# A change to a kernel

A Trainium2 kernel in Tile for eight cores. Each change is traced through the code before it is run; then its result is given, and at the end why.

## The inputs

From the reference program:

~~~python
D_MODEL = 2048
BATCH = 1
SEQ = 256
DEPTH = 1
MIX_WIDTH = D_MODEL
POOL_WIDTH = MIX_WIDTH // 2
RWKV_WIDTH = MIX_WIDTH - POOL_WIDTH
POOL_WINDOWS = (2, 4, 8, 16)
N_POOL_GROUPS = len(POOL_WINDOWS)
POOL_GROUP = POOL_WIDTH // N_POOL_GROUPS
HEAD_SIZE = 64
N_RWKV_HEADS = RWKV_WIDTH // HEAD_SIZE
D_DECAY_LORA = 64
D_AAA_LORA = 64
D_MV_LORA = 32
D_GATE_LORA = 160
D_FF = 4 * D_MODEL
D_PLE = 256
NORM_EPS = 1e-6
GN_EPS = 64e-5
SHIFT_WIDTH = 3 * RWKV_WIDTH + D_DECAY_LORA + D_AAA_LORA + D_GATE_LORA
IN_WIDTH = POOL_WIDTH + SHIFT_WIDTH
kernel_name = "hymba_pool_rwkv7_hybrid"
_drawn_inputs = setup_float32
def setup_float32(seed: int = 0) -> dict:
    key = jax.random.key(0)
    ks = iter(jax.random.split(key, 40))
    f32 = jnp.float32
    def nrm(shape, scale):
        return jax.random.normal(next(ks), shape, f32) * scale
    def unif(shape, lo, hi):
        return jax.random.uniform(next(ks), shape, f32, minval=lo, maxval=hi)
    L, Lm1, D, R = DEPTH, DEPTH - 1, D_MODEL, RWKV_WIDTH
    return {
        "x": nrm((BATCH, SEQ, D), 1.0),
        "p": nrm((DEPTH, BATCH, SEQ, D_PLE), 1.0),
        "attn_norm": 1.0 + nrm((L, D), 0.02),
        "w_in": nrm((L, D, IN_WIDTH), D ** -0.5),
        "mu_shift": unif((L, SHIFT_WIDTH), 0.0, 1.0),
        "w_vres_dn": nrm((Lm1, D, D_MV_LORA), D ** -0.5),
        "mu_vres": unif((Lm1, D_MV_LORA), 0.0, 1.0),
        "v0": nrm((Lm1, R), 0.5),
        "v_up": nrm((Lm1, D_MV_LORA, R), D_MV_LORA ** -0.5),
        "pool_w": nrm((L, N_POOL_GROUPS, POOL_GROUP, POOL_GROUP), POOL_GROUP ** -0.5),
        "pool_scale": 0.5 + nrm((L, POOL_WIDTH), 0.1),
        "w0": unif((L, R), -4.0, 1.0),
        "w_up": nrm((L, D_DECAY_LORA, R), D_DECAY_LORA ** -0.5),
        "a0": nrm((L, R), 0.3),
        "a_up": nrm((L, D_AAA_LORA, R), D_AAA_LORA ** -0.5),
        "g_up": nrm((L, D_GATE_LORA, R), D_GATE_LORA ** -0.5),
        "k_k": 0.85 + nrm((L, R), 0.05),
        "k_a": 1.0 + nrm((L, R), 0.05),
        "r_k": nrm((L, N_RWKV_HEADS, HEAD_SIZE), 0.1),
        "gn_g": 1.0 + nrm((L, R), 0.02),
        "gn_b": nrm((L, R), 0.02),
        "w_out": nrm((L, MIX_WIDTH, D), MIX_WIDTH ** -0.5),
        "mlp_norm": 1.0 + nrm((L, D), 0.02),
        "w_ffn_up": nrm((L, D, D_FF), D ** -0.5),
        "w_ffn_down": nrm((L, D_FF, D), D_FF ** -0.5),
        "ple_norm": 1.0 + nrm((L, D), 0.02),
        "w_ple_gate": nrm((L, D, D), D ** -0.5),
        "w_ple_proj": nrm((L, D_PLE, D), D_PLE ** -0.5),
        "final_norm": 1.0 + nrm((D,), 0.02),
    }
def setup_float32(seed=0):
    import zlib
    import numpy as np
    out = dict(_drawn_inputs(seed))
    spreads = {}
    factors = {'attn_norm': 3.654,
     'k_k': 47.686,
     'k_a': 2.773,
     'gn_g': 155.484,
     'gn_b': 165.842,
     'mlp_norm': 10.407,
     'ple_norm': 200.0,
     'final_norm': 20.332,
     'p': 8.0,
     'pool_scale': 6.216,
     'w_ple_gate': 8.0,
     'w_ple_proj': 8.0}
    for name, (base, spread) in spreads.items():
        noise = np.random.default_rng([zlib.crc32(name.encode()), seed]).standard_normal(out[name].shape)
        drawn = base * np.exp(spread * noise) if base else spread * noise
        out[name] = __import__('jax').numpy.asarray(drawn.astype(out[name].dtype))
    for name, factor in factors.items():
        out[name] = (out[name] * factor).astype(out[name].dtype)
    return out
def setup_inputs():
    return {k: jnp.asarray(v).astype(jnp.bfloat16) for k, v in setup_float32(0).items()}
~~~

## The kernel

This version passes the check below. Parts that the changes do not touch are left out, as marked.

~~~python
import math
import ml_dtypes
import numpy as np
import concourse.bass as bass
from concourse import mybir
ALL = ("core_a", "core_b", "hbm")
AF = mybir.ActivationFunctionType
OP = mybir.AluOpType
BF = mybir.dt.bfloat16
F32 = mybir.dt.float32
def input_shard_spec():
    spec = {
# ... lines 13 to 26 left out
def _masks():
    t = np.arange(64)
    row, col = t[:, None], t[None, :]
# ... lines 30 to 43 left out
def _const_pack():
    ms = _masks()
    ident = np.eye(128, dtype=np.float32)
# ... lines 47 to 67 left out
def kernel(tc, ins, outs):
# ... lines 69 to 71 left out
    with tc.sbuf_pool(name="sb", bufs=1) as sb, tc.psum_pool(name="pp", bufs=1) as pp:
        cnt = [0]
        def T(shape, dt=BF, name=None, tag=None):
            cnt[0] += 1
            if name is None and tuple(shape)[1:] == (256,) and dt == F32:
                return sb.tile(shape, dt, name=f"t{cnt[0]}", tag="tf", bufs=7)
            if name is None and tuple(shape) == (128, 4, 64) and dt == BF:
                return sb.tile(shape, dt, name=f"t{cnt[0]}", tag="m4", bufs=16)
            if name is None and tuple(shape) == (128, 4, 128) and dt == F32:
                return sb.tile(shape, dt, name=f"t{cnt[0]}", tag="rl", bufs=2)
            if tag is not None:
                return sb.tile(shape, dt, name=name, tag=tag, bufs=1)
            return sb.tile(shape, dt, name=name or f"t{cnt[0]}")
        def PS(dt=F32):
            cnt[0] += 1
            t = pp.tile([128, 512], F32, name=f"ps{cnt[0]}", tag="ps", bufs=7)
            return t[:] if dt == F32 else t[:].bitcast(BF)
        V, A, PE = nc.vector, nc.scalar, nc.tensor
        lall = T([36, 8, 256], name="lall")
        poolall = T([128, 8, 256], name="poolall")
        rwall = [T([128, 8, 128], name=f"rwall{h}") for h in range(2)]
        finall = [T([128, 8, 257], name=f"finall{h}") for h in range(2)]
# ... lines 94 to 97 left out
        dall = [[xTv[:, h, j].rearrange("p (r t) -> p r t", r=8) for j in range(2)] for h in range(2)]
        x2w = T([128, 2, 16, 128], name="x2w")
        x2all = [[x2w[:, h, 8 * j:8 * j + 8, :] for j in range(2)] for h in range(2)]
# ... lines 101 to 103 left out
        with tc.collective(replica_groups=G8, shared_outs=[s[:] for s in shared], sems=20) as cc, tc.manual_schedule():
            semi = [0]
            def send(dst, src, pat="R p f -> S p R f", kind="repeat"):
                i = semi[0]
                semi[0] += 1
                inc = cc.remote_dma_broadcast_einops(dst, src, remote_sem=cc.sems[i], **{kind: pat})
                cc.wait_inc(cc.sems[i], inc, acquire=[dst])
# ... lines 111 to 113 left out
            GP = nc.gpsimd
            xs = T([128, 4, 2, 512], name="xs", tag="xs")
# ... lines 116 to 123 left out
            svA, svB, svC = (T([32, 128], name=f"sv{i}") for i in range(3))
            for t in (svA, svB, svC):
                GP.memset(t[:], 0.0)
            lw = T([36, 10, 128], name="lw")
# ... lines 128 to 167 left out
            wo = T([128, 16, 256], name="wo", tag="wo2")
# ... lines 169 to 185 left out
            ident = cst[:, 0:128]
# ... lines 187 to 190 left out
            ones = cst[:, 418:546]
            mk = {n: cst[:, 546 + 64 * i:610 + 64 * i] for i, n in enumerate(_MN)}
            def mb(n, k=2):
                return mk[n].unsqueeze(1).to_broadcast([128, k, 64])
# ... lines 195 to 197 left out
            def keepwarm(n):
                for _ in range(n):
                    PE.matmul(wps[:], lhsT=zer[:], rhs=zer[:].unsqueeze(1).to_broadcast([128, 4, 128]), start=True, stop=True)
# ... lines 201 to 208 left out
            halfs = T([128, 1], name="halfs")
            V.memset(halfs[:], 0.5)
            zcs = {}
# ... lines 212 to 214 left out
            def rsq(out, ssq, scale, eps, n, k=1):
                m = T([n, k], F32)
                V.tensor_scalar(m[:], ssq, scale, eps, OP.mult, OP.add)
                GP.tensor_tensor(out, m[:], nhalf[0:n, 0:k], OP.pow)
# ... lines 219 to 226 left out
            A.activation(dum[:], nhalf[0:1, 0:1], AF.Tanh)
            sso = T([128, 1], F32, name="sso")
            A.activation(warm[:], xown[:], AF.Square, accum_out=sso[:])
            zl_p = PS()
            def zl_mm(q):
                for kt in range(4 * q, 4 * q + 4):
                    PE.matmul(zl_p[0:36, 0:256], lhsT=wl[:, kt, :], rhs=xT[:, kt, :], start=kt == 0, stop=kt == 15)
            rown = T([128, 1], F32, name="rown")
            for q in range(4):
                tp = PS(BF).rearrange("p (k t) -> p k t", k=4)
                for k in range(4):
                    for a in range(2):
                        PE.transpose(tp[:, k, a * 128:(a + 1) * 128], xs[:, q, a, k * 128:(k + 1) * 128], ident)
                if q == 1:
                    so_p = PS()
                    PE.matmul(so_p[:, 0:1], lhsT=blkf[:], rhs=sso[:], start=True, stop=True)
                    rsq(rown[:], so_p[:, 0:1], 1.0 / 2048, 1e-6, 128)
                    send(rall[:], rown[:])
                for k in range(4):
                    kt = q * 4 + k
                    if k < (4, 2, 2, 2)[q]:
                        V.tensor_scalar(xT[:, kt, :], tp[:, k, :], an[:, kt:kt + 1], None, OP.mult)
                    else:
                        A.activation(xT[:, kt, :], tp[:, k, :], AF.Copy, scale=an[:, kt:kt + 1])
                if q == 3:
                    V.tensor_copy(identf[:], ident)
# ... lines 253 to 263 stand in the diff
                return scs[id(sv)][0:p, o + j:o + j + 1]
            zl_s = T([36, 256], F32, name="zl_s")
            A.activation(zl_s[:], zl_p[0:36, 0:256], AF.Copy)
            rhs = T([128, 8, 32], F32, name="rhs")
            V.tensor_tensor(rhs[:], rall[:].to_broadcast([128, 8, 32]), tm.unsqueeze(1).to_broadcast([128, 8, 32]), OP.mult)
            keepwarm(1)
            rb_p = PS()
            PE.matmul(rb_p[:, 0:256], lhsT=onesf[:], rhs=rhs[:].rearrange("p r t -> p (r t)"), start=True, stop=True)
# ... lines 272 to 277 stand in the diff
            def shift(nm, zp, n, mucol, outs_, deng, rbv=None):
                zc = zcs[nm]
                V.tensor_tensor(zc[:, 1:257], zp[0:n, 0:256], rb[0:n, :] if rbv is None else rbv, OP.mult)
                df = T([n, 256], F32)
                deng.tensor_tensor(df[:], zc[:, 0:256], zc[:, 1:257], OP.subtract)
                for o in outs_:
                    V.scalar_tensor_tensor(o, df[:], mucol, zc[:, 1:257], OP.mult, OP.add)
            zl = T([36, 256], F32, name="zl")
            shift("l", zl_s, 36, col("mul", 0, 36), [zl[:]], V, rb_p[0:36, 0:256])
            tl = T([36, 256], F32)
            A.activation(tl[:], zl[:], AF.Tanh, scale=lco[:, 3:4])
# ... lines 289 to 291 left out
            V.scalar_tensor_tensor(ls[:], tl[:], lco[:, 2:3], al[:], OP.mult, OP.add)
            send(lall[:], ls[:])
# ... lines 294 to 299 left out
            SY.dma_start(out=lw[:, 6:10, :], in_=gup[16:160, :].rearrange("(i p) c -> p i c", p=36))
            wvd(1)
            addrow(SY, svC, "rk", ins["r_k"][0].rearrange("h j -> (h j)").unsqueeze(0))
            wpd(0)
            addrow(SY, svC, "gg", ins["gn_g"][:])
# ... lines 305 to 309 left out
            pw = T([128, 2, 128], name="pw")
            SY.dma_start(out=pw[:], in_=ins["pool_w"][0, 0].rearrange("(k p) d -> p k d", p=128))
            pm_d = nc.inline_tensor(_pool_mats(), name="pm_d")
            pm = T([128, 2, 256], name="pm", tag="pm")
            SY.dma_start(out=pm[:], in_=pm_d[bass.ds(psy // 2, 1)].rearrange("a (k p) t -> p (a k) t", p=128))
            addrow(SY, svC, "mn", ins["mlp_norm"][0].rearrange("(j p) -> j p", p=128), 2)
            wod(0)
            addrow(SY, svC, "pn", ins["ple_norm"][0].rearrange("(j p) -> j p", p=128), 2)
            wod(1)
            xo = T([128, 2, 256], name="xo", tag="xo")
            SY.dma_start(out=xo[:], in_=x[0, :, bass.ds(psy * 256, 256)].rearrange("(a p) c -> p a c", p=128))
            wod(2)
            wod(3)
            wj = T([128, 2, 256], name="wj")
            SY.dma_start(out=wj[:], in_=ins["w_ple_proj"][0].rearrange("(k p) c -> p k c", p=128))
            pt = T([128, 2, 256], name="pt")
            SY.dma_start(out=pt[:], in_=ins["p"][0, 0].rearrange("(a p) c -> p a c", p=128))
# ... lines 327 to 333 left out
            k_p = PS()
            zmm(ws["k"], 128, k_p)
            k_ = T([128, 256], F32, name="k_")
            shift("k", k_p, 128, col("muk"), [k_[:]], V)
            kks = T([128, 256], name="kks", tag="kks")
            A.activation(kks[:], k_[:], AF.Square, scale=col("kk"))
            kk0 = T([128, 256], F32)
# ... lines 341 to 347 stand in the diff
            ua_p = PS()
            lora([(0, 0), (1, 1)], ua_p, 0)
            lora([(2, 1), (3, 2), (4, 3)], ua_p, 256)
# ... lines 351 to 373 stand in the diff
            HS = (slice(0, 64), slice(64, 128))
            e5 = -0.5 * math.exp(-0.5)
            def F128(dt=F32):
                cnt[0] += 1
                return sb.tile([128, 128], dt, name=f"f{cnt[0]}", tag="f128", bufs=8)
            def M2(n=2, name=None, dt=BF):
# ... lines 380 to 383 left out
            def c2(ap):
                return ap.rearrange("p (c s) -> p c s", c=2)
            def PS3(n):
                return PS()[:, 0:64 * n].rearrange("p (c s) -> p c s", c=n)
            def mm4(out, lhsT, rhs, extra=()):
                for c in range(2):
                    for h in HS:
                        prs = [(lhsT, rhs), *extra]
                        for n, (l, r) in enumerate(prs):
                            PE.matmul(out(c)[h], lhsT=l(c)[h], rhs=r(c)[h], start=n == 0, stop=n == len(prs) - 1)
# ... lines 394 to 396 left out
            vz = []
            def vmm(kt):
                if kt == 0:
                    vz.append(PS())
                PE.matmul(vz[0][:, 0:256], lhsT=gate_v[:, kt, :], rhs=xT[:, kt, :], start=kt == 0, stop=kt == 15)
# ... lines 402 to 404 left out
            zpt, dT = zdt[:, 0], zdt[:, 1]
            rstd = T([128, 2], F32, name="rstd")
            qz = [None, None]
            def qmm(a, kt):
# ... lines 409 to 411 left out
                if kt == 15:
                    A.activation(zpt[:, a, :], qz[a][:, 0:256], AF.Copy, scale=rstd[:, a:a + 1])
# ... lines 414 to 417 left out
            def fill(n):
                for _ in range(n):
                    if nfill[0] < len(fillers):
                        fillers[nfill[0]]()
                        nfill[0] += 1
            wk = T([128, 8, 256], F32, name="wk", tag="xs")
            L, Ep, En, Ea, ta, km, r_, v_ = (wk[:, i, :] for i in range(8))
            at, rt, bt, kt_ = ([M2(2, f"{n}{h}") for h in range(2)] for n in ("at", "rt", "bt", "kt"))
            rtf, ktf, MrkT = ([M2(2, f"{n}{h}", F32) for h in range(2)] for n in ("rtf", "ktf", "MrkT"))
            A1, A1T, O32, O32T, O64, IM, IMT = ([None, None] for _ in range(7))
            MakT, MrbT, pa_, X, Z = ([None, None] for _ in range(5))
            Fs = T([128, 3], F32, name="Fs")
            F = T([128, 3], F32, name="F")
            L3 = L.rearrange("p (c s) -> p c s", c=4)
            tws = [F128(), F128()]
            for h in range(2):
                A.activation(tws[h][:], ua_p[:, 128 * h:128 * h + 128], AF.Tanh, bias=hw0[:], scale=0.5)
            for h in range(2):
                A.activation(ta[:, H2[h]], ua_p[:, 256 + 128 * h:384 + 128 * h], AF.Tanh, bias=ha0[:], scale=0.5)
            Lcs, lds = [F128(), F128()], [F128(), F128()]
            def ldecay(h):
# ... lines 439 to 496 stand in the diff
                A.activation(km1[:], ta[:, sl], AF.Identity, scale=hka[:], bias=omka[:])
                GP.tensor_tensor(km[:, sl], km1[:], k_[:, sl], OP.mult)
                GP.tensor_tensor(ktf[h][:], c2(km[:, sl]), c2(En[:, sl]), OP.mult)
                GP.tensor_copy(kt_[h][:], ktf[h][:])
                A.activation(Ep[:, sl], Lcs[h][:], AF.Exp)
            i64 = lambda c: mk["i64"]
            def pair(lx, rx, lz, rz, ex=None, ez=None, nf=0):
# ... lines 504 to 506 left out
                V.tensor_copy(Xo[:], px)
                mm4(ch(pz), ch(lz), ch(rz), extra=[(i64, ch(ez))] if ez is not None else ())
                A.activation(Zo[:], pz, AF.Copy)
                fill(nf)
                return Xo, Zo
# ... lines 512 to 533 stand in the diff
            for h in range(2):
                pK = PS3(2)
                mm4(ch(pK), ch(kt_[h]), ch(at[h]))
                MakT[h] = M2()
# ... lines 538 to 553 stand in the diff
                tk_p = PS(BF)[:, 0:384].rearrange("p (m c s) -> p m c s", m=3, c=2)
                for m, src in enumerate((bt[h], kt_[h], at[h])):
                    for c in range(2):
                        for hh in HS:
                            PE.transpose(tk_p[hh, m, c, :], src[hh, c, :], ident[hh, hh])
                A.activation(vbk[h][:, 0:2], tk_p[:, 0:2], AF.Copy)
                A.activation(WA[h][:, :, 1, :], tk_p[:, 2], AF.Copy)
            T2, T1 = [None, None], [None, None]
            for h in range(2):
                T2[h], T1[h] = pair(O32T[h], X[h], O32[h], Z[h], nf=2)
            for h in range(2):
                vt_p = PS3(2)
                vh = c2(v_[:, H2[h]])
                for c in range(2):
                    for hh in HS:
                        PE.transpose(vt_p[hh, c, :], vh[hh, c, :], identf[hh, hh])
                V.tensor_copy(vtf[h][:], vt_p)
                A.activation(vbk[h][:, 2], vt_p, AF.Copy)
            Bt = [lambda c, h=h: vbk[h][:, 0, c, :] for h in range(2)]
            Kt = [lambda c, h=h: vbk[h][:, 1, c, :] for h in range(2)]
            Vt = [lambda c, h=h: vbk[h][:, 2, c, :] for h in range(2)]
            for h in range(2):
                X[h], Z[h] = pair(Z[h], T2[h], X[h], T1[h], X[h], Z[h], nf=1)
            for h in range(2):
# ... lines 578 to 583 stand in the diff
            T64, Z64 = [None, None], [None, None]
            for h in range(2):
                pT1 = PS3(2)
                mm4(ch(pT1), ch(O64[h]), ch(Z[h]))
# ... lines 588 to 593 stand in the diff
                mm4(lambda c: pR[:, 2 + c, :], ch(ktf[h]), ch(rtf[h]))
                MrbT[h] = M2()
                V.tensor_tensor(MrbT[h][:], pR[:, 0:2, :], mb("ui"), OP.mult)
                V.tensor_tensor(MrkT[h][:], pR[:, 2:4, :], mb("ui"), OP.mult)
            for h in range(2):
                pZ = PS3(2)
                mm4(ch(pZ), ch(X[h]), ch(T64[h]), extra=[(i64, ch(Z[h]))])
# ... lines 601 to 606 stand in the diff
            for h in range(2):
                pU = PS()[:, 0:256].rearrange("p (c x s) -> p c x s", c=2, x=2)
                mm4(lambda c: pU[:, c, :, :], ch(Z64[h]), lambda c: WA[h][:, c, :, :])
                Uv[h], Ua[h] = M2(), M2()
                V.tensor_copy(Ua[h][:], pU[:, :, 1, :])
                A.activation(Uv[h][:], pU[:, :, 0, :], AF.Copy)
                fill(2)
            for h in range(2):
# ... lines 615 to 618 left out
                V.tensor_tensor(PT[h][:], pP[:, 0:2, :], mb("i64"), OP.add)
                V.tensor_tensor(RT[h][:], pP[:, 2:4, :], rtf[h][:], OP.add)
                fill(1)
            mixs = [T([128, 128], name=f"mix{h}") for h in range(2)]
            mv = T([128, 4, 2], F32, name="mv")
# ... lines 624 to 630 stand in the diff
                s_p = PS()
                for hh in HS:
                    prs = [(Bt[h](i), Uv[h][:, i, :]), (Kt[h](i), Vt[h](i))] + ([(PT[h][:, i, :], S[:])] if S is not None else [])
# ... lines 634 to 640 stand in the diff
                S = Ss[c]
                y_p = PS()
                for hh in HS:
                    prs = [(MrkT[h][:, i, :], vtf[h][:, i, :]), (MrbT[h][:, i, :], Uv[h][:, i, :])] + ([(RT[h][:, i, :], S[:])] if S is not None else [])
                    for n, (l, r) in enumerate(prs):
                        PE.matmul(y_p[hh, 0:64], lhsT=l[hh], rhs=r[hh], start=n == 0, stop=n == len(prs) - 1)
                V.bn_stats(st[:, c, :], y_p[:, 0:64])
                V.bn_aggr(mv[:, c, :], st[:, c, :])
                ys.append(y_p)
            yns, rss = [None] * 2, [None] * 2
            def gn_rs(hf):
                rss[hf] = T([128, 2], F32, name=f"rs{hf}")
                rsq(rss[hf][:], mv[:, 2 * hf:2 * hf + 2, 1], 1.0, 64e-5, 128, 2)
            def mixout(hf):
# ... lines 655 to 657 left out
                yt_p = PS()
                for i in range(2):
                    V.tensor_scalar(yn[:, i, :], ys[c + i][:, 0:64], mv[:, c + i, 0:1], rs[:, i:i + 1], OP.subtract, OP.mult)
                    for hh in HS:
                        PE.transpose(yt_p[hh, i * 64:(i + 1) * 64], yn[hh, i, :], identf[hh, hh])
                my = F128()
# ... lines 664 to 704 stand in the diff
            for hf in range(2):
                tsl = slice(hf * 128, hf * 128 + 128)
                ops = []
                for j in range(2):
                    o_p = PS()
                    ops.append(o_p)
                    for R in range(8):
                        PE.matmul(o_p[:, 0:128], lhsT=wo[:, 8 + R, j * 128:(j + 1) * 128], rhs=rwall[hf][:, R, :], start=R == 0, stop=R == 7)
                    V.scalar_tensor_tensor(x1g[hf][:, j, :], o_p[:, 0:128], col("mn", j), xom[:, j, tsl], OP.mult, OP.add)
                send(x1all[hf], x1g[hf][:].rearrange("p j t -> p (j t)"))
                for j in range(2):
                    V.tensor_tensor(x1[:, j, tsl], ops[j][:, 0:128], xoT[:, j, tsl], OP.add)
                A.activation(sq1[:, :, tsl], x1[:, :, tsl], AF.Square)
            wd = T([128, 8, 2048], name="wd")
            GP.tensor_copy(wd[0:1, 0:1, 0:1], x1g[1][0:1, 1:2, 0:1])
            for cb in range(8):
                SY.dma_start(out=wd[:, :, cb * 256:cb * 256 + 256],
                             in_=ins["w_ffn_down"][0, :, cb * 256:cb * 256 + 256].rearrange("(k p) c -> p k c", p=128))
            wg = T([128, 16, 256], name="wg", tag="wp")
            for hf in range(4):
                SY.dma_start(out=wg[:, hf * 4:hf * 4 + 4, :], in_=ins["w_ple_gate"][0, hf * 512:(hf + 1) * 512, :].rearrange("(k p) c -> p k c", p=128))
            def ssq1_a():
                s1_p = PS()
                for j in range(2):
                    PE.matmul(s1_p[0:1, 0:256], lhsT=ones[:, 0:1], rhs=sq1[:, j, :], start=j == 0, stop=j == 1)
                s1 = T([1, 256], F32)
                A.activation(s1[:], s1_p[0:1, 0:256], AF.Copy)
                send(sq1all[:], s1[:], "R p f -> S (R p) f")
            r2b = T([128, 256], F32, name="r2b")
            def ssq1_b():
                s1b_p = PS()
# ... lines 736 to 741 stand in the diff
            hfs = []
            for hf in range(2):
                hT = hTw[:, hf]
                for f4 in range(2):
                    u_p = PS().rearrange("p (f t) -> p f t", f=4)
                    for f in range(4):
                        ft = f4 * 4 + f
                        for kt in range(16):
                            PE.matmul(u_p[:, f, :], lhsT=wu[:, kt, ft * 128:(ft + 1) * 128],
                                      rhs=x1all[hf][:, kt // 2, (kt % 2) * 128:(kt % 2) * 128 + 128], start=kt == 0, stop=kt == 15)
                    rl = T([128, 4, 128], F32)
                    A.activation(rl[:], u_p, AF.Relu)
                    V.tensor_tensor(hT[:, f4 * 4:f4 * 4 + 4, :], rl[:], rl[:], OP.mult)
                hfs.append(hT)
# ... lines 756 to 841 stand in the diff
~~~

## The check

Each version is built for the chip and then run in the instruction-level simulator with its race detector on. The run must end, and the outputs must be finite and agree with the reference within bounds. A version can fail by a data race, a semaphore race, a deadlock, NaN or inf, wrong values, a read of memory that it has not written, or a refusal by the build. The simulator fills memory that was never written with NaN and refuses most reads of bytes that still belong to an earlier tile. Tile gives a tile its slot at its first write; tiles of one tag take their slots in the order in which the code first writes them, while other ready work may be reordered; a deadlock over slots is found when the kernel is built.

## Change 1, to the kernel above

~~~diff
--- before.py
+++ after.py
@@ -253,11 +253,14 @@
             for q in range(4):
                 zl_mm(q)
             scs = {}
-            def unpack(sv, name):
+            def unpack(sv, name, act=False):
                 sv_p = PS(BF)
                 PE.transpose(sv_p[:, 0:32], sv[:], ident[0:32, 0:32])
                 sc = T([128, 32], F32, name=name)
-                V.tensor_copy(sc[:], sv_p[:, 0:32])
+                if act:
+                    A.activation(sc[:], sv_p[:, 0:32], AF.Copy)
+                else:
+                    V.tensor_copy(sc[:], sv_p[:, 0:32])
                 scs[id(sv)] = sc
             def col(n, j=0, p=128):
                 sv, o = rows[n]
@@ -272,6 +275,12 @@
             unpack(svA, "scA")
             rb = T([128, 256], F32, name="rb")
             A.activation(rb[:], rb_p[:, 0:256], AF.Copy)
+            unpack(svB, "scB", True)
+            hw0, ha0, hka, omka = (T([128, 1], F32) for _ in range(4))
+            GP.tensor_scalar(hw0[:], col("w0"), 0.5, None, OP.mult)
+            GP.tensor_scalar(ha0[:], col("a0"), 0.5, None, OP.mult)
+            GP.tensor_scalar(hka[:], col("ka"), 0.5, None, OP.mult)
+            GP.tensor_scalar(omka[:], col("ka"), -0.5, 1.0, OP.mult, OP.add)
             def zmm(wt, n, zp, kts=range(16)):
                 for kt in kts:
                     PE.matmul(zp[0:n, 0:256], lhsT=wt[:, kt, :], rhs=xT[:, kt, :], start=kt == 0, stop=kt == 15)
@@ -341,7 +350,8 @@
             V.tensor_scalar(kk0[:], k_[:], col("kk"), None, OP.mult)
             r_p = PS()
             zmm(ws["r"], 128, r_p)
-            unpack(svB, "scB")
+            zr = zcs["r"]
+            V.tensor_tensor(zr[:, 1:257], r_p[:, 0:256], rb[:], OP.mult)
             def lora(pairs, p, o):
                 for n, (i, r) in enumerate(pairs):
                     PE.matmul(p[:, o:o + 256], lhsT=lw[:, i, :], rhs=lall[:, r, :], start=n == 0, stop=n == len(pairs) - 1)
@@ -351,23 +361,10 @@
             kn_p = PS()
             for a in range(2):
                 PE.matmul(kn_p[:, 2 * a:2 * a + 2], lhsT=kks[:, a * 128:(a + 1) * 128], rhs=hsel, start=True, stop=True)
-            g_p = PS()
-            lora([(5, 3), (6, 4), (7, 5), (8, 6), (9, 7)], g_p, 0)
-            gb_p = PS()
-            for i in range(5, 10):
-                PE.matmul(gb_p[:, 0:1], lhsT=lw[:, i, :], rhs=halfs[0:36, :], start=i == 5, stop=i == 9)
-            keepwarm(2)
-            hw0, ha0, hka, omka = (T([128, 1], F32) for _ in range(4))
-            V.tensor_scalar(hw0[:], col("w0"), 0.5, None, OP.mult)
-            V.tensor_scalar(ha0[:], col("a0"), 0.5, None, OP.mult)
-            V.tensor_scalar(hka[:], col("ka"), 0.5, None, OP.mult)
-            V.tensor_scalar(omka[:], col("ka"), -0.5, 1.0, OP.mult, OP.add)
             knm = T([128, 4], F32, name="knm")
             V.tensor_scalar(knm[:], kn_p[:, 0:4], 1e-24, None, OP.max)
             rnt = T([128, 4], F32, name="rnt")
             GP.tensor_tensor(rnt[:], knm[:], nhalf[:], OP.pow)
-            zr = zcs["r"]
-            V.tensor_tensor(zr[:, 1:257], r_p[:, 0:256], rb[:], OP.mult)
             rdf = T([128, 256], F32)
             GP.tensor_tensor(rdf[:], zr[:, 0:256], zr[:, 1:257], OP.subtract)
             H2 = [slice(0, 128), slice(128, 256)]
@@ -439,58 +436,72 @@
                 sl = H2[h]
                 V.tensor_scalar(lds[h][:], tws[h][:], e5, e5, OP.mult, OP.add)
                 V.tensor_tensor_scan(L[:, sl], rmask[:, sl], lds[h][:], 0.0, OP.mult, OP.add)
-            def lexp(h):
-                sl = H2[h]
+            def lcen(h):
                 Lh = L3[:, 2 * h:2 * h + 2, :]
-                Lc, La = Lcs[h], F128()
-                V.scalar_tensor_tensor(c2(Lc[:]), Lh[:, :, 63:64].to_broadcast([128, 2, 64]), -0.5, Lh, OP.mult, OP.add)
-                A.activation(En[:, sl], Lc[:], AF.Exp, scale=-1.0)
-                V.tensor_tensor(La[:], Lc[:], lds[h][:], OP.subtract)
-                A.activation(Ea[:, sl], La[:], AF.Exp)
-            def lab(h):
-                sl = H2[h]
-                akk = F128()
-                V.scalar_tensor_tensor(akk[:], ta[:, sl], 1.0, kkn[:, sl], OP.add, OP.mult)
-                V.scalar_tensor_tensor(bt[h][:], c2(akk[:]), 0.5, c2(En[:, sl]), OP.mult, OP.mult)
-                V.scalar_tensor_tensor(at[h][:], c2(kkn[:, sl]), -1.0, c2(Ea[:, sl]), OP.mult, OP.mult)
+                V.scalar_tensor_tensor(c2(Lcs[h][:]), Lh[:, :, 63:64].to_broadcast([128, 2, 64]), -0.5, Lh, OP.mult, OP.add)
+                A.activation(En[:, H2[h]], Lcs[h][:], AF.Exp, scale=-1.0)
+            def lprev(h):
+                La = F128()
+                V.tensor_tensor(La[:], Lcs[h][:], lds[h][:], OP.subtract)
+                A.activation(Ea[:, H2[h]], La[:], AF.Exp)
             def mab_mm(h):
                 pA = PS3(4)
                 pa_[h] = pA
                 mm4(lambda c: pA[:, c, :], ch(at[h]), ch(bt[h]))
                 mm4(lambda c: pA[:, 2 + c, :], ch(bt[h]), ch(at[h]))
+            pas = [T([128, 4, 64], name=f"pas{h}") for h in range(2)]
             def mab_mask(h):
                 pA = pa_[h]
                 A1[h], A1T[h] = M2(), M2()
                 V.tensor_tensor(A1[h][:], pA[:, 0:2, :], mb("l16"), OP.mult)
                 V.tensor_tensor(A1T[h][:], pA[:, 2:4, :], mb("u16"), OP.mult)
+                A.activation(pas[h][:], pA, AF.Copy)
                 IM[h], IMT[h] = M2(), M2()
                 GP.tensor_tensor(IM[h][:], A1[h][:], mb("i64"), OP.add)
                 GP.tensor_tensor(IMT[h][:], A1T[h][:], mb("i64"), OP.add)
             ldecay(0)
-            lexp(0)
+            lcen(0)
+            ldecay(1)
+            lprev(0)
             rnx = T([128, 4, 64], name="rnx")
             V.tensor_copy(rnx[:], rnt[:].unsqueeze(2).to_broadcast([128, 4, 64]))
             rnx2 = rnx[:].rearrange("p x j -> p (x j)")
+            lcen(1)
+            lprev(1)
+            fill(8)
             rn_p = PS()
             for a in range(2):
                 PE.matmul(rn_p[:, a * 128:(a + 1) * 128], lhsT=rnx2[:, a * 128:(a + 1) * 128], rhs=ident, start=True, stop=True)
+            g_p = PS()
+            lora([(5, 3), (6, 4), (7, 5), (8, 6), (9, 7)], g_p, 0)
+            for i in range(5, 10):
+                PE.matmul(g_p[:, 256:257], lhsT=lw[:, i, :], rhs=halfs[0:36, :], start=i == 5, stop=i == 9)
             kkn = T([128, 256], F32, name="kkn")
-            for h in range(2):
+            akks = [F128(), F128()]
+            def lab_a(h):
                 V.tensor_tensor(kkn[:, H2[h]], kk0[:, H2[h]], rn_p[:, H2[h]], OP.mult)
-                if h == 0:
-                    lab(0)
-            fill(8)
+                V.scalar_tensor_tensor(akks[h][:], ta[:, H2[h]], 1.0, kkn[:, H2[h]], OP.add, OP.mult)
+            def lab_b(h):
+                V.scalar_tensor_tensor(bt[h][:], c2(akks[h][:]), 0.5, c2(En[:, H2[h]]), OP.mult, OP.mult)
+                V.scalar_tensor_tensor(at[h][:], c2(kkn[:, H2[h]]), -1.0, c2(Ea[:, H2[h]]), OP.mult, OP.mult)
+            lab_a(0)
+            lab_b(0)
+            fill(4)
             mab_mm(0)
-            ldecay(1)
+            fill(4)
+            lab_a(1)
             mab_mask(0)
-            lexp(1)
-            lab(1)
-            fill(4)
+            lab_b(1)
             mab_mm(1)
+            keepwarm(2)
+            mab_mask(1)
             for a in range(2):
                 V.scalar_tensor_tensor(warm[:, 0:128], identf[:], 1.0, rb[:, a * 128:(a + 1) * 128], OP.mult, OP.mult, accum_out=rstd[:, a:a + 1])
             V.scalar_tensor_tensor(r_, rdf[:], col("mur"), zr[:, 1:257], OP.mult, OP.add)
-            mab_mask(1)
+            unpack(svC, "scC", True)
+            gbias = T([128, 1], F32, name="gbias")
+            gs = T([128, 256], F32, name="gs")
+            G1 = T([128, 256], F32, name="G1")
             for h in range(2):
                 sl = H2[h]
                 km1 = F128()
@@ -512,22 +523,28 @@
             B2, B2T, B4, B4T, B8, B8T, P1, P1T, P2, P2T = ([None, None] for _ in range(10))
             for h in range(2):
                 B2[h], B2T[h] = pair(A1T[h], A1[h], A1[h], A1T[h], nf=2)
+            A.activation(gbias[:], g_p[:, 256:257], AF.Copy)
+            A.activation(gs[:], g_p[:, 0:256], AF.Identity, bias=gbias[:])
+            A.activation(G1[:], gs[:], AF.Copy, scale=col("gg"))
             for h in range(2):
                 O32[h], O32T[h] = M2(), M2()
-                V.tensor_tensor(O32[h][:], pa_[h][:, 0:2, :], mb("l32"), OP.mult)
-                V.tensor_tensor(O32T[h][:], pa_[h][:, 2:4, :], mb("u32"), OP.mult)
+                GP.tensor_tensor(O32[h][:], pas[h][:, 0:2, :], mb("l32"), OP.mult)
+                GP.tensor_tensor(O32T[h][:], pas[h][:, 2:4, :], mb("u32"), OP.mult)
+            shift("v", vz[0], 128, col("muv"), [v_], V)
             for h in range(2):
                 B4[h], B4T[h] = pair(B2T[h], B2[h], B2[h], B2T[h], nf=2)
                 P1[h], P1T[h] = pair(IMT[h], B2[h], IM[h], B2T[h], IM[h], IMT[h], nf=2)
             for h in range(2):
                 O64[h] = M2()
-                V.tensor_tensor(O64[h][:], pa_[h][:, 0:2, :], mb("l64"), OP.mult)
+                GP.tensor_tensor(O64[h][:], pas[h][:, 0:2, :], mb("l64"), OP.mult)
             for h in range(2):
                 V.tensor_tensor(rtf[h][:], c2(r_[:, H2[h]]), c2(Ep[:, H2[h]]), OP.mult)
                 GP.tensor_copy(rt[h][:], rtf[h][:])
             for h in range(2):
                 B8[h], B8T[h] = pair(B4T[h], B4[h], B4[h], B4T[h], nf=2)
                 P2[h], P2T[h] = pair(P1T[h], B4[h], P1[h], B4T[h], P1[h], P1T[h], nf=2)
+            br = T([128, 256], name="br", tag="kks")
+            V.scalar_tensor_tensor(br[:], r_, col("rk"), km, OP.mult, OP.mult)
             vbk = [T([128, 3, 2, 64], name=f"vbk{h}") for h in range(2)]
             vtf = [T([128, 2, 64], F32, name=f"vtf{h}") for h in range(2)]
             WA = [T([128, 2, 2, 64], name=f"WA{h}") for h in range(2)]
@@ -538,16 +555,6 @@
                 V.tensor_tensor(MakT[h][:], pK, mb("us"), OP.mult)
             for h in range(2):
                 X[h], Z[h] = pair(P2T[h], B8[h], P2[h], B8T[h], P2[h], P2T[h], nf=2)
-            shift("v", vz[0], 128, col("muv"), [v_], V)
-            unpack(svC, "scC")
-            gbias = T([128, 1], F32, name="gbias")
-            V.tensor_copy(gbias[:], gb_p[:, 0:1])
-            gs = T([128, 256], F32, name="gs")
-            A.activation(gs[:], g_p[:, 0:256], AF.Identity, bias=gbias[:])
-            G1 = T([128, 256], F32, name="G1")
-            A.activation(G1[:], gs[:], AF.Copy, scale=col("gg"))
-            br = T([128, 256], name="br", tag="kks")
-            V.scalar_tensor_tensor(br[:], r_, col("rk"), km, OP.mult, OP.mult)
             bo_p = PS()
             PE.matmul(bo_p[:, 0:256], lhsT=bones, rhs=br[:], start=True, stop=True)
             for h in range(2):
@@ -578,6 +585,12 @@
                 pW = PS3(2)
                 mm4(ch(pW), ch(MakT[h]), Vt[h])
                 A.activation(WA[h][:, :, 0, :], pW, AF.Copy)
+            fill(100)
+            for m in range(2):
+                d_p = PS()
+                for a in range(2):
+                    PE.matmul(d_p[:, 0:256], lhsT=zpt[:, a, m * 128:(m + 1) * 128], rhs=pm[:, a, :], start=a == 0, stop=a == 1)
+                A.activation(dT[:, m, :], d_p[:, 0:256], AF.Copy)
             A2 = T([128, 256], F32, name="A2")
             V.tensor_tensor(A2[:], bo_p[:, 0:256], v_, OP.mult)
             V.scalar_tensor_tensor(A2[:], A2[:], col("gb"), gs[:], OP.add, OP.mult)
@@ -588,6 +601,12 @@
                 T64[h] = M2()
                 V.tensor_copy(T64[h][:], pT1)
                 fill(1)
+            po_p = PS()
+            for m in range(2):
+                PE.matmul(po_p[:, 0:256], lhsT=pw[:, m, :], rhs=dT[:, m, :], start=m == 0, stop=m == 1)
+            po = T([128, 256], name="po")
+            A.activation(po[:], po_p[:, 0:256], AF.Copy, scale=col("psc"))
+            send(poolall[:], po[:])
             for h in range(2):
                 pR = PS3(4)
                 mm4(lambda c: pR[:, c, :], ch(bt[h]), ch(rt[h]))
@@ -601,6 +620,12 @@
                 Z64[h] = M2()
                 V.tensor_copy(Z64[h][:], pZ)
                 fill(1)
+            xoT = T([128, 2, 256], F32, name="xoT", tag="xoT")
+            xo_p = PS(BF).rearrange("p (j t) -> p j t", j=4)
+            for j in range(2):
+                for a in range(2):
+                    PE.transpose(xo_p[:, j, a * 128:(a + 1) * 128], xo[:, a, j * 128:(j + 1) * 128], ident)
+            A.activation(xoT[:], xo_p[:, 0:2, :], AF.Copy)
             V.tensor_tensor(Fs[:].unsqueeze(2), L3[:, 0:3, 63:64], L3[:, 1:4, 63:64], OP.add)
             A.activation(F[:], Fs[:], AF.Exp, scale=0.5)
             Uv, Ua, PT, RT = ([None, None] for _ in range(4))
@@ -624,7 +649,6 @@
             st = T([128, 4, 6], F32, name="st")
             Ss = [None]
             ys = []
-            xoT = T([128, 2, 256], F32, name="xoT", tag="xoT")
             def state(c):
                 h, i = c // 2, c % 2
                 S = Ss[-1]
@@ -634,7 +658,7 @@
                     for n, (l, r) in enumerate(prs):
                         PE.matmul(s_p[hh, 0:64], lhsT=l[hh], rhs=r[hh], start=n == 0, stop=n == len(prs) - 1)
                 Sn = T([128, 64], name=f"S{c}")
-                V.tensor_scalar(Sn[:], s_p[:, 0:64], F[:, c:c + 1], None, OP.mult)
+                A.activation(Sn[:], s_p[:, 0:64], AF.Copy, scale=F[:, c:c + 1])
                 Ss.append(Sn)
             def outp(c):
                 h, i = c // 2, c % 2
@@ -664,41 +688,27 @@
                 V.tensor_tensor(my[:], yt_p[:, 0:128], G1[:, H2[hf]], OP.mult)
                 V.tensor_tensor(mixs[hf][:], my[:], A2[:, H2[hf]], OP.add)
                 send(rwall[hf][:], mixs[hf][:])
-            fill(100)
+            xom = T([128, 2, 256], F32, name="xom", tag="pj")
+            def wpool(j):
+                o_p = PS()
+                for R in range(8):
+                    PE.matmul(o_p[:, 0:256], lhsT=wo[:, R, j * 128:(j + 1) * 128], rhs=poolall[:, R, :], start=R == 0, stop=R == 7)
+                V.tensor_tensor(xoT[:, j, :], xoT[:, j, :], o_p[:, 0:256], OP.add)
+                A.activation(xom[:, j, :], xoT[:, j, :], AF.Copy, scale=col("mn", j))
             state(0)
             outp(0)
             state(1)
             outp(1)
             gn_rs(0)
             state(2)
-            for m in range(2):
-                d_p = PS()
-                for a in range(2):
-                    PE.matmul(d_p[:, 0:256], lhsT=zpt[:, a, m * 128:(m + 1) * 128], rhs=pm[:, a, :], start=a == 0, stop=a == 1)
-                A.activation(dT[:, m, :], d_p[:, 0:256], AF.Copy)
+            outp(2)
+            wpool(0)
             mixout(0)
-            outp(2)
             outp(3)
             gn_rs(1)
-            po_p = PS()
-            for m in range(2):
-                PE.matmul(po_p[:, 0:256], lhsT=pw[:, m, :], rhs=dT[:, m, :], start=m == 0, stop=m == 1)
-            po = T([128, 256], name="po")
-            A.activation(po[:], po_p[:, 0:256], AF.Copy, scale=col("psc"))
-            send(poolall[:], po[:])
-            xo_p = PS(BF).rearrange("p (j t) -> p j t", j=4)
-            for j in range(2):
-                for a in range(2):
-                    PE.transpose(xo_p[:, j, a * 128:(a + 1) * 128], xo[:, a, j * 128:(j + 1) * 128], ident)
-            A.activation(xoT[:], xo_p[:, 0:2, :], AF.Copy)
+            wpool(1)
             mixout(1)
-            xom = T([128, 2, 256], F32, name="xom", tag="pj")
-            for j in range(2):
-                o_p = PS()
-                for R in range(8):
-                    PE.matmul(o_p[:, 0:256], lhsT=wo[:, R, j * 128:(j + 1) * 128], rhs=poolall[:, R, :], start=R == 0, stop=R == 7)
-                V.tensor_tensor(xoT[:, j, :], xoT[:, j, :], o_p[:, 0:256], OP.add)
-                V.tensor_scalar(xom[:, j, :], xoT[:, j, :], col("mn", j), None, OP.mult)
+            keepwarm(3)
             x1 = T([128, 2, 256], F32, name="x1")
             sq1 = T([128, 2, 256], name="sq1")
             x1g = [T([128, 2, 128], name=f"x1g{h}") for h in range(2)]
@@ -736,6 +746,24 @@
                 PE.matmul(s1b_p[:, 0:256], lhsT=onesf[0:8, :], rhs=sq1all[:], start=True, stop=True)
                 V.tensor_scalar(r2b[:], s1b_p[:, 0:256], 1.0 / 2048, 1e-6, OP.mult, OP.add)
                 V.reciprocal(r2b[:], r2b[:])
+            pT_p = PS(BF).rearrange("p (j t) -> p j t", j=4)
+            for j in range(2):
+                for a in range(2):
+                    PE.transpose(pT_p[:, j, a * 128:(a + 1) * 128], pt[:, a, j * 128:(j + 1) * 128], ident)
+            pT = T([128, 2, 256], name="pT", tag="pm")
+            A.activation(pT[:], pT_p[:, 0:2, :], AF.Copy)
+            keepwarm(2)
+            pj = T([128, 2, 256], F32, name="pj", tag="pj")
+            for a in range(2):
+                pj_p = PS()
+                for j in range(2):
+                    PE.matmul(pj_p[:, 0:256], lhsT=pT[:, j, a * 128:(a + 1) * 128], rhs=wj[:, j, :], start=j == 0, stop=j == 1)
+                A.activation(pj[:, a, :], pj_p[:, 0:256], AF.Copy, scale=0.5)
+            keepwarm(2)
+            tw = T([128, 8, 256], F32, name="tw", tag="xs")
+            x1pn, x2 = tw[:, 0:2, :], tw[:, 2:4, :]
+            for j in range(2):
+                GP.tensor_scalar(x1pn[:, j, :], x1[:, j, :], col("pn", j), None, OP.mult)
             dsw = T([128, 2, 2, 8, 128], name="dsw", tag="wo2")
             dsend = [[dsw[:, h, j] for j in range(2)] for h in range(2)]
             hTw = T([128, 2, 8, 128], name="hTw", tag="wv")
@@ -756,86 +784,106 @@
                 if hf == 0:
                     ssq1_a()
             ssq1_b()
-            for hf in range(2):
+            def down(hf, j, d0, n):
                 hT = hfs[hf]
-                for j in range(2):
-                    for d4 in range(2):
-                        dn_p = PS().rearrange("p (f t) -> p f t", f=4)
-                        for dd in range(4):
-                            mt = (d4 * 4 + dd) * 2 + j
-                            for ft in range(8):
-                                PE.matmul(dn_p[:, dd, :], lhsT=wd[:, ft, mt * 128:(mt + 1) * 128], rhs=hT[:, ft, :], start=ft == 0, stop=ft == 7)
-                        if d4 == 0:
-                            V.tensor_copy(dsend[hf][j][:, 0:4, :], dn_p)
-                        else:
-                            A.activation(dsend[hf][j][:, 4:8, :], dn_p, AF.Copy)
-                    send(dall[hf][j], dsend[hf][j], "R p S f -> S p R f", "rearrange")
-            pT_p = PS(BF).rearrange("p (j t) -> p j t", j=4)
-            for j in range(2):
-                for a in range(2):
-                    PE.transpose(pT_p[:, j, a * 128:(a + 1) * 128], pt[:, a, j * 128:(j + 1) * 128], ident)
-            pT = T([128, 2, 256], name="pT", tag="pm")
-            A.activation(pT[:], pT_p[:, 0:2, :], AF.Copy)
-            pj = T([128, 2, 256], F32, name="pj", tag="pj")
-            for a in range(2):
-                pj_p = PS()
-                for j in range(2):
-                    PE.matmul(pj_p[:, 0:256], lhsT=pT[:, j, a * 128:(a + 1) * 128], rhs=wj[:, j, :], start=j == 0, stop=j == 1)
-                A.activation(pj[:, a, :], pj_p[:, 0:256], AF.Copy, scale=0.5)
-            x2 = T([128, 2, 256], F32, name="x2", tag="xoT")
-            for hf in range(2):
+                dn_p = PS().rearrange("p (f t) -> p f t", f=4)
+                for dd in range(n):
+                    mt = (d0 + dd) * 2 + j
+                    for ft in range(8):
+                        PE.matmul(dn_p[:, dd, :], lhsT=wd[:, ft, mt * 128:(mt + 1) * 128], rhs=hT[:, ft, :], start=ft == 0, stop=ft == 7)
+                V.tensor_tensor(dsend[hf][j][:, d0:d0 + n, :], dn_p[:, 0:n, :],
+                                r2b[:, hf * 128:hf * 128 + 128].unsqueeze(1).to_broadcast([128, n, 128]), OP.mult)
+            def a2a(hf, j):
+                send(dall[hf][j], dsend[hf][j], "R p S f -> S p R f", "rearrange")
+            sq2 = tw[:, 6, :].bitcast(BF).rearrange("p (h j t) -> p h j t", h=2, j=2)
+            def x2sum(hf, j):
                 tsl = slice(hf * 128, hf * 128 + 128)
-                sq2 = T([128, 2, 128])
-                for j in range(2):
-                    r_p = PS()
-                    for R in range(8):
-                        PE.matmul(r_p[:, 0:128], lhsT=ident, rhs=dall[hf][j][:, R, :], start=R == 0, stop=R == 7)
-                    V.tensor_tensor(x2[:, j, tsl], r_p[:, 0:128], r2b[:, tsl], OP.mult)
-                    V.tensor_tensor(x2[:, j, tsl], x2[:, j, tsl], x1[:, j, tsl], OP.add)
-                    x2g = T([128, 128])
-                    V.tensor_scalar(x2g[:], x2[:, j, tsl], col("pn", j), None, OP.mult)
-                    send(x2all[hf][j], x2g[:])
-                    A.activation(sq2[:, j, :], x2[:, j, tsl], AF.Square)
+                r_p = PS()
+                for R in range(8):
+                    PE.matmul(r_p[:, 0:128], lhsT=ident, rhs=dall[hf][j][:, R, :], start=R == 0, stop=R == 7)
+                x2g = T([128, 128])
+                V.scalar_tensor_tensor(x2g[:], r_p[:, 0:128], col("pn", j), x1pn[:, j, tsl], OP.mult, OP.add)
+                send(x2all[hf][j], x2g[:])
+                V.tensor_tensor(x2[:, j, tsl], r_p[:, 0:128], x1[:, j, tsl], OP.add)
+                A.activation(sq2[:, hf, j, :], x2[:, j, tsl], AF.Square)
+            xts = [None, None]
+            pjx = tw[:, 4:6, :]
+            def s2mm(hf):
+                tsl = slice(hf * 128, hf * 128 + 128)
                 s2_p = PS()
                 for j in range(2):
-                    PE.matmul(s2_p[:, 0:1], lhsT=sq2[:, j, :], rhs=ones[:, 0:1], start=j == 0, stop=j == 1)
+                    PE.matmul(s2_p[:, 0:1], lhsT=sq2[:, hf, j, :], rhs=ones[:, 0:1], start=j == 0, stop=j == 1)
                 s2 = T([128, 1], F32)
                 V.tensor_copy(s2[:], s2_p[:, 0:1])
                 send(sq2all[hf][:], s2[:])
-            fins = []
-            for hf in range(2):
-                tsl = slice(hf * 128, hf * 128 + 128)
                 xt_p = PS()
                 for j in range(2):
                     PE.matmul(xt_p[:, j * 128:(j + 1) * 128], lhsT=x2[:, j, tsl], rhs=identf[:], is_transpose=True, start=True, stop=True)
+                V.tensor_tensor(pjx[:, hf, :], xt_p[:, 0:256], pj[:, hf, :], OP.add)
+            hr2 = [None, None]
+            gts = [None, None]
+            def gate_r(hf):
                 s2s = T([128, 1], F32)
                 V.tensor_reduce(s2s[:], sq2all[hf][:].rearrange("p r f -> p (r f)"), mybir.AxisListType.X, OP.add)
-                r2 = T([128, 1], F32)
-                rsq(r2[:], s2s[:], 1.0 / 2048, 1e-6, 128)
-                hr2 = T([128, 1], F32)
-                V.tensor_scalar(hr2[:], r2[:], 0.5, None, OP.mult)
-                gt_p = PS()
-                for j in range(2):
-                    for R in range(8):
-                        PE.matmul(gt_p[:, 0:256], lhsT=x2all[hf][j][:, R, :], rhs=wg[:, 2 * R + j, :], start=j == 0 and R == 0, stop=j == 1 and R == 7)
-                tg = T([128, 256], F32)
-                A.activation(tg[:], gt_p[:, 0:256], AF.Tanh, scale=hr2[:])
+                hr2[hf] = T([128, 1], F32, name=f"hr2{hf}")
+                rsq(hr2[hf][:], s2s[:], 4.0 / 2048, 4e-6, 128)
+            def gate_mm(hf, j):
+                if j == 0:
+                    gts[hf] = PS()
+                for R in range(8):
+                    PE.matmul(gts[hf][:, 0:256], lhsT=x2all[hf][j][:, R, :], rhs=wg[:, 2 * R + j, :], start=j == 0 and R == 0, stop=j == 1 and R == 7)
+            tgs = [None, None]
+            def gate_t(hf):
+                tgs[hf] = T([128, 256], F32)
+                A.activation(tgs[hf][:], gts[hf][:, 0:256], AF.Tanh, scale=hr2[hf][:])
+            def final_x(hf):
                 x3 = T([128, 256], F32)
-                V.scalar_tensor_tensor(x3[:], tg[:], 1.0, pj[:, hf, :], OP.add, OP.mult)
-                V.tensor_tensor(x3[:], x3[:], xt_p[:, 0:256], OP.add)
+                V.tensor_tensor(x3[:], tgs[hf][:], pj[:, hf, :], OP.mult)
+                V.tensor_tensor(x3[:], x3[:], pjx[:, hf, :], OP.add)
                 fin = T([128, 257], name=f"fin{hf}")
                 jk = T([128, 256])
-                s3p = T([128, 1], F32)
-                A.activation(jk[:], x3[:], AF.Square, accum_out=s3p[:])
-                V.tensor_copy(fin[:, 256:257], s3p[:])
+                A.activation(jk[:], x3[:], AF.Square, accum_out=fin[:, 256:257])
                 V.tensor_tensor(fin[:, 0:256], x3[:], fnb[:], OP.mult)
                 send(finall[hf][:], fin[:])
             obw = T([128, 2, 8, 256], name="obw", tag="wo2")
-            for hf in range(2):
+            def final_o(hf):
                 s3 = T([128, 1], F32)
                 V.tensor_reduce(s3[:], finall[hf][:, :, 256:257].rearrange("p r f -> p (r f)"), mybir.AxisListType.X, OP.add)
                 r3 = T([128, 1], F32)
                 rsq(r3[:], s3[:], 1.0 / 2048, 1e-6, 128)
                 ob = obw[:, hf]
-                V.tensor_scalar(ob, finall[hf][:, :, 0:256], r3[:], None, OP.mult)
-                nc.sync.dma_start(out=outs[0][0, hf * 128:(hf + 1) * 128, :], in_=ob.rearrange("p r f -> p (r f)"))
+                for q, eng in ((0, nc.sync), (1, nc.scalar)):
+                    V.tensor_scalar(ob[:, 4 * q:4 * q + 4], finall[hf][:, 4 * q:4 * q + 4, 0:256], r3[:], None, OP.mult)
+                    eng.dma_start(out=outs[0][0, hf * 128:(hf + 1) * 128, q * 1024:q * 1024 + 1024], in_=ob[:, 4 * q:4 * q + 4].rearrange("p r f -> p (r f)"))
+            down(0, 0, 0, 4)
+            down(0, 0, 4, 4)
+            a2a(0, 0)
+            down(0, 1, 0, 4)
+            down(0, 1, 4, 4)
+            a2a(0, 1)
+            down(1, 0, 0, 4)
+            x2sum(0, 0)
+            down(1, 0, 4, 4)
+            a2a(1, 0)
+            x2sum(0, 1)
+            down(1, 1, 0, 4)
+            s2mm(0)
+            down(1, 1, 4, 2)
+            down(1, 1, 6, 2)
+            a2a(1, 1)
+            gate_r(0)
+            gate_mm(0, 0)
+            gate_mm(0, 1)
+            gate_t(0)
+            x2sum(1, 0)
+            x2sum(1, 1)
+            s2mm(1)
+            final_x(0)
+            gate_mm(1, 0)
+            gate_r(1)
+            keepwarm(2)
+            gate_mm(1, 1)
+            gate_t(1)
+            final_x(1)
+            final_o(0)
+            final_o(1)
~~~

### Trace

1. The diff, in order:
   - `unpack` gains an ACT path.
   - svB is unpacked early, and `hw0`..`omka` move to GpSimd.
   - `zr` moves up. `gb_p` is dropped in favour of `g_p[:, 256:257]`.
   - Decay is split into `lcen`/`lprev`, and `lab` into `lab_a`/`lab_b` (tag `f128`, 8 slots). `pas` is a bf16 copy of `pA`. The fills move.
   - Masks O32/O64 go to GpSimd. shift v, svC, `gs`, `G1`, `br` move up.
   - `d_p`, `po`, the `poolall` send and `xoT` move before the state chain. `state` scales on ACT. `wpool` is new.
   - `pT` and `pj` move before the FFN. `tw` takes tag `xs`.
   - `down` multiplies by `r2b`. The tail is cut into functions. `accum_out` goes into bf16 `fin`. Output goes by two DMA queues.

2. svB early. `GP.tensor_scalar(hw0[:], col("w0"), 0.5, None, OP.mult)` reads `sc`, an SBUF fp32 tile written by the ACT copy, so GpSimd touches no PSUM. Are the svB rows loaded before `unpack(svB, "scB", True)`? The addrow calls for w0, a0 and ka are in left-out lines. The printed ones after this point (`rk`, `gg`, `mn`, `pn`) name svC. `col("kk")` was already used before the old svB unpack, so it is in svA. Nothing printed puts an svB row late; this stays unseen.

3. `g_p`. The lora group covers columns 0..255 and ends; then five matmuls with start at i == 5 write column 256, same bank. The second start clears written-bits over the bank, not data (the Trainium skill, PSUM page), and the first group takes no further matmul. Its 256 columns survive. Total 257 of 512 columns, legal. Readers are `gbias` and `gs`, later on ACT.

4. Tag `f128`. First writes: tws0, tws1, lds0, Lcs0, lds1, La0, Lcs1, La1. That is eight. The ninth, `akks[0]`, needs a freed slot: tws0 was last read by `ldecay(0)`, tws1 by `ldecay(1)`, both earlier. akks0 and akks1 take those. lds0, last read in `lprev(0)`, and La0, read by the `Ea` exponent already issued, are free for the two km1. Lcs is still live until `Ep`, and is not needed for reuse. No wait on a later instruction.

5. Fillers. `shift("v", vz[0], 128, ...)` now comes after fill(8), fill(4), fill(4) and two B2 pairs at nf=2: 20 fillers. Are all 16 `vmm` among them? The list order is left out. Before the change 36 had run at that point, so all-q-first (32 then v) was already impossible. Sixteen v first fits. With v first, the first 16 run before the `rstd` lines and none needs `rstd`; `qmm` with kt == 15 and a=0 is filler 32, in the B4/P1 group or later, after the `accum_out=rstd` writes. `zpt` therefore reads written data.

6. `pas`. `A.activation(pas[h][:], pA, AF.Copy)` stands before both uses `pas[h][:, 0:2, :]` and `[:, 2:4, :]`. The bank is read by V and A; Tile serializes same-bank pairs. All later reads of `pa_` are gone, so the two banks are released earlier. Masking after bf16 rounding gives the same numbers as rounding after a 0/1 mask.

7. PSUM slots, seven. Around B2: vz, g_p, one qz, and one or two for the pair; rn_p and the pA tiles have earlier readers. Total at most five plus the other half's pair. Around the state chain: y0, y1, y2, s_p of state 2, wpool's o_p, yt_p in `mixout(0)`: six at most with s_p, and s_p's reader precedes. y3 comes after y0 and y1 have been read. Every holder's last reader precedes the next allocation that could need it; no cycle.

8. State. `A.activation(Sn[:], s_p[:, 0:64], AF.Copy, scale=F[:, c:c + 1])` is called with c=0,1,2; F has 3 columns. `outp(3)` uses `Ss[3]`, appended by `state(2)`, printed earlier. Good.

9. Pool. `fill(100)` finishes both qz, so `zpt` is whole before `d_p`; `pm`, `pw`, `xo` have DMAs earlier. `po` is sent before both `rwall` sends on every core. Semaphore indices: rall 0, lall 1, poolall 2, rwall 3-4, x1all 5-6, sq1all 7, dall 4, x2all 4, sq2all 2, finall 2: 20, equal to `sems=20`. Each core runs the same order, so index and destination agree. `wpool(0)` waits for a send that no later instruction feeds. xoT is written by ACT before the `wpool` addition.

10. Tags of one buffer. `pj` reuses `xom`: last read in the `x1g` loop, earlier. `pT` reuses `pm`: last read at d_p. `tw` [128,8,256] fp32 is 8192 bytes, as `wk`; `wk` was last read by A2 and `Fs`, earlier. `xs` is also 8192. Regions: x1pn 0:2, x2 2:4, pjx 4:6, sq2 at 6: 256 fp32 = 512 bf16 = 2·2·128. No overlap. Growth from `pas` is 2·512 bytes; the two old `sq2` tiles, 2·512 bytes, are gone.

11. FFN down. `r2b` is written by `ssq1_b()` before the first `down`. It is per token and equal on all partitions (a sum through ones), so scaling at the sender commutes with the sum over ranks. Calls give d0/n: 0/4, 4/4 for the first three blocks; (1,1): 0/4, 4/2, 6/2. All eight destinations are filled before `a2a(1, 1)`. One PSUM input, r2b in SBUF: legal.

12. `x2sum`: x2g = r·pn + x1·pn, same as (r+x1)·pn. `rsq(..., 4.0/2048, 4e-6)` is half of the old root: (4m)^-0.5 = 0.5·m^-0.5. x3 = t·pj + (xt + pj), same as (t+1)·pj + xt. `s2mm(0)` runs after both `x2sum(0, j)`; `s2mm(1)` after both of half 1. `gate_mm` reads x2all after the sends. `final_x(0)` has tgs[0] and pjx half 0.

13. V queue: `gate_r(0)` waits for sq2all[0] before this core's `x2sum(1, 0)`. Peers send sq2all[0] in `s2mm(0)`, which needs only dall[0] and earlier. No mutual wait.

14. `accum_out=fin[:, 256:257]` is bf16. Could the build refuse it as low-precision accumulation? The ScalarE table page says the accumulator adds fp32 results inside the engine and that bf16 or fp32 operands and the accumulator output work the same whichever table is read; only the written value is rounded, as the old copy did. Whether the builder has such a check here is not printed. `fin` columns 0..255 come from V and column 256 from ACT, disjoint, both before the send.

15. Output: q=0 and q=1 write columns 0..1023 and 1024..2047 from separate slices of `obw`; obw reuses `dsw` after its sends. Complete and disjoint.

16. Weighing. No certain fault was found. What stays open are the svB rows and filler order in left-out lines, and the bf16 `accum_out`. The riskiest new access is `vz[0]` read after 20 fillers, closed as far as printed by the count fill(8)+fill(4)+fill(4) = 16. The forecast is a pass.

Verdict before the run: it passes the check (chance of passing: 77 in 100).

### Result

The version was refused by the build.

~~~text
ValueError: Not accumulating in float32! This might be a precision bug. Fix or silence `with nc.allow_low_precision(reason=...):`
~~~

## Trying a fix

Step 14 of the trace named this fault and left it open. The message's "Not accumulating in float32!" is the builder's check on the accumulator output `accum_out=fin[:, 256:257]`, where `fin` has the default bf16. A repair can give the Square an fp32 accumulator and then round into column 256.

~~~diff
--- before.py
+++ after.py
@@ -843,5 +843,7 @@
                 fin = T([128, 257], name=f"fin{hf}")
                 jk = T([128, 256])
-                A.activation(jk[:], x3[:], AF.Square, accum_out=fin[:, 256:257])
+                s3p = T([128, 1], F32)
+                A.activation(jk[:], x3[:], AF.Square, accum_out=s3p[:])
+                V.tensor_copy(fin[:, 256:257], s3p[:])
                 V.tensor_tensor(fin[:, 0:256], x3[:], fnb[:], OP.mult)
                 send(finall[hf][:], fin[:])
~~~

The accumulator becomes an fp32 `[128, 1]` tile, as in the kernel before the change, and the copy puts its value into `fin[:, 256:257]` before the send. The other `accum_out` targets, `sso` and `rstd`, are fp32 already. The two small tiles were there before the change. The refusal came before scheduling, so a hidden fault in the filler order, slots of `f128` or `ps`, SBUF space or a race may still show. Chance of passing: 72 in 100.

The patched version was refused by the build.

~~~text
(Matmult: I-927)Source Kernel "test_kernel:timed_kernel"File "kernel.py",line 576 [INTERNAL_ERROR] [NCC_IBIR151] PSUM partition on transpose matrix multiplication outputs must be 0, got partition 64 instead! - Please open a support ticket at https:/issues/new. You may also be able to obtain more information using the 'XLA_IR_DEBUG' and 'XLA_HLO_DEBUG' environment variables.
~~~

### A second try, on top of the first

The first try's cause held: the precision refusal is gone, and another one that it hid now shows. Counted by the hunk headers, line 576 is `PE.transpose(vt_p[hh, c, :], vh[hh, c, :], identf[hh, hh])`; the first patch lies after it. For `hh = slice(64, 128)` its output starts at PSUM partition 64, the message's 64, where a transpose output must start at 0. The line is the same in the passing version, so likely the new order or placement around it lets this build check apply; the print does not settle which. A repair can form the same transposes without transpose mode. A plain fp32 matmul against `identf` does so, and `mm4` already writes such outputs at 64. The fp32 transpose into `yt_p` has the same form and is mended too.

~~~diff
--- before.py
+++ after.py
@@ -574,5 +574,5 @@
                 for c in range(2):
                     for hh in HS:
-                        PE.transpose(vt_p[hh, c, :], vh[hh, c, :], identf[hh, hh])
+                        PE.matmul(vt_p[hh, c, :], lhsT=vh[hh, c, :], rhs=identf[hh, hh], start=True, stop=True)
                 V.tensor_copy(vtf[h][:], vt_p)
                 A.activation(vbk[h][:, 2], vt_p, AF.Copy)
@@ -684,5 +684,5 @@
                     V.tensor_scalar(yn[:, i, :], ys[c + i][:, 0:64], mv[:, c + i, 0:1], rs[:, i:i + 1], OP.subtract, OP.mult)
                     for hh in HS:
-                        PE.transpose(yt_p[hh, i * 64:(i + 1) * 64], yn[hh, i, :], identf[hh, hh])
+                        PE.matmul(yt_p[hh, i * 64:(i + 1) * 64], lhsT=yn[hh, i, :], rhs=identf[hh, hh], start=True, stop=True)
                 my = F128()
                 V.tensor_tensor(my[:], yt_p[:, 0:128], G1[:, H2[hf]], OP.mult)
~~~

Both fp32 outputs at partition 64 become ordinary matmuls of the form already used with `ktf` and `rtf`. Each is a single closed group, so a later start clears bits only and no sum is lost. Tiles, slots and readers stay the same. The bf16 transposes into `tk_p` keep partition 64; they stand earlier and were not named, but the unexplained trigger could reach them. Simulation has not yet been reached, so a race or deadlock may remain. Chance of passing: 56 in 100.

The patched version passed the check.

The run confirms that the build accepts the patched version and that it passes the simulator; it was not run on a chip. The fp32 `s3p` cures the precision fault. The second cause says "a transpose output must start at 0", but bf16 `tk_p` transposes still start at 64 and pass. Its trigger was a guess; the left-out `yn` was taken as fp32. Plain matmuls give up transpose mode, and `yt_p` was not tested alone.

## Why change 1 failed

The accumulator rule comes from the builder's message: the accumulator output of this `A.activation` must be float32 unless `nc.allow_low_precision` is given. `fin` takes bf16 from the default `dt=BF` of `T`. Before the change, the fp32 `s3p` took the sum and a separate copy rounded it.

The back end's later refusal names a transpose whose output starts in the upper half of the partitions. No general ban follows from it: the starting kernel passed with these same transposes into `vt_p` and `yt_p`. What brought the refusal on is not settled by the runs. They show only that the build accepts the version once both are plain matmuls against `identf`, which yield the same transpose.

On a chip. The build refuses this version, so no program exists and nothing reaches a chip.

The trace in hindsight. Step 14 met the right operand and asked the right question, then left it open: "Whether the builder has such a check here is not printed." The ScalarE tables page was used to show that the engine takes such an output, which says nothing about a builder's own check. The check section lists "a refusal by the build" among the ways to fail, so the open question bore directly on the verdict. Every `accum_out` target printed in the starting kernel is fp32: `sso[:]`, `rstd[:, a:a + 1]` and `s3p[:]`. Step 16 instead called the `vz[0]` read the riskiest new access.

The later refusal could hardly be foreseen from the code: it named a line that the change leaves as it was and that had passed before.

To carry over. When a change folds a copy away by pointing the `accum_out` of an `A.activation` straight at a destination tile, look up that tile's dtype, defaults of the helper included: this builder refuses such an accumulator output that is not float32 unless the low-precision allowance is given.
